# A change to a kernel

A Trainium2 kernel in raw Bass for eight cores. Each change is traced through the code before it is run; then its result is given, and at the end why.

## The inputs

From the reference program:

~~~python
D_MODEL = 2048
BATCH = 4
SEQ = 2048
DEPTH = 1
DEC_BATCH = 32
DEC_SEQ = 4
PAST_LEN = 8192
HEAD_DIM = 128
H_A = 8
H_B = 4
C_B = 128
H_M = 4
W_A = H_A * HEAD_DIM
W_B = H_B * C_B
W_M = H_M * HEAD_DIM
MIX_WIDTH = W_A + W_B + W_M
D_FF = 5632
DILATED = ((128, 1), (512, 4), (2048, 16))
WIN_MAX = 2048
BLK = 128
CHUNK = 128
N_MEM = 256
N_BUCKETS = 32
REL_MAX_DIST = WIN_MAX
EPS = 1e-6
SCALE = HEAD_DIM ** -0.5
IN_SPLITS = (W_A, 2 * W_A, 3 * W_A, 3 * W_A + W_B, 3 * W_A + 2 * W_B)
IN_WIDTH = 3 * W_A + 2 * W_B + W_M
def setup_inputs(seed: int = 0) -> dict:
    key = jax.random.key(seed)
    keys = iter(jax.random.split(key, 40))
    def nrm(shape, scale=1.0):
        return scale * jax.random.normal(next(keys), shape, jnp.float32)
    def gain(shape):
        return 1.0 + 0.05 * nrm(shape)
    w_buf = min(WIN_MAX, PAST_LEN)
    return {
        'x_prompt': nrm((BATCH, SEQ, D_MODEL)),
        'x_sample': nrm((DEC_BATCH, DEC_SEQ, D_MODEL)),
        'cache_win_k': nrm((DEPTH, DEC_BATCH, w_buf, H_A, HEAD_DIM)),
        'cache_win_v': nrm((DEPTH, DEC_BATCH, w_buf, H_A, HEAD_DIM)),
        'cache_mem_k': nrm((DEPTH, DEC_BATCH, N_MEM, H_M, HEAD_DIM)),
        'cache_mem_v': nrm((DEPTH, DEC_BATCH, N_MEM, H_M, HEAD_DIM)),
        'mem_prompt': nrm((BATCH, N_MEM, D_MODEL)),
        'rel_bias': nrm((N_BUCKETS, H_A), 0.5),
        'g_ffn1': gain((DEPTH, D_MODEL)),
        'w1_gate': nrm((DEPTH, D_MODEL, D_FF), D_MODEL ** -0.5),
        'w1_up': nrm((DEPTH, D_MODEL, D_FF), D_MODEL ** -0.5),
        'w1_down': nrm((DEPTH, D_FF, D_MODEL), D_FF ** -0.5),
        'g_mix': gain((DEPTH, D_MODEL)),
        'w_in': nrm((DEPTH, D_MODEL, IN_WIDTH), D_MODEL ** -0.5),
        'g_qa': gain((DEPTH, HEAD_DIM)),
        'g_ka': gain((DEPTH, HEAD_DIM)),
        'g_sgu': gain((DEPTH, H_B, C_B)),
        'w_sgu': nrm((DEPTH, H_B, CHUNK, CHUNK), CHUNK ** -0.5),
        'b_sgu': 1.0 + 0.1 * nrm((DEPTH, H_B, CHUNK)),
        'g_qm': gain((DEPTH, HEAD_DIM)),
        'g_mem': gain((DEPTH, D_MODEL)),
        'w_mem_kv': nrm((DEPTH, D_MODEL, 2 * W_M), D_MODEL ** -0.5),
        'g_km': gain((DEPTH, HEAD_DIM)),
        'g_mix_out': gain((DEPTH, MIX_WIDTH)),
        'w_out': nrm((DEPTH, MIX_WIDTH, D_MODEL), MIX_WIDTH ** -0.5),
        'g_ffn2': gain((DEPTH, D_MODEL)),
        'w2_gate': nrm((DEPTH, D_MODEL, D_FF), D_MODEL ** -0.5),
        'w2_up': nrm((DEPTH, D_MODEL, D_FF), D_MODEL ** -0.5),
        'w2_down': nrm((DEPTH, D_FF, D_MODEL), D_FF ** -0.5),
    }
~~~

## The kernel

This version passes the check below. Parts that the changes do not touch are left out, as marked.

~~~python
import contextlib
import numpy as np
import concourse.bass as bass
import concourse.mybir as mybir
from concourse.bass_utils import run_bass_kernel_spmd
F32 = mybir.dt.float32
BF16 = mybir.dt.bfloat16
AF = mybir.ActivationFunctionType
ALU = mybir.AluOpType
AX = mybir.AxisListType
NCORES = 8
D = 2048
# ... lines 13 to 15 left out
TP = 1024
TS = 16
T = TP + TS
# ... lines 19 to 38 left out
        self.off = off
# ... lines 40 to 55 left out
class Banks:
    def __init__(self):
        self.use = list(range(8))
        self.turn = 0
        self.n = 0
        self.count = {}
        self.holder = [None] * 8
        self.bank = {}
        self.full = {}
        self.freed = {}
    def take(self, label, by, b):
# ... lines 67 to 69 left out
        before = self.holder[b]
        self.count[by] = self.count.get(by, 0) + 1
# ... lines 72 to 75 left out
def item_parts(t):
    if t in (0, 1):
        q0, k0 = (0, 7) if t == 0 else (256, 9)
    elif t in (6, 7):
# ... lines 80 to 82 left out
    if t in (2, 3, 8, 9):
        out = []
        for i in range(2):
            r = (t % 2) * 2 + i
            half = 0 if t < 4 else 1
            for j, ct in enumerate((1, 2) if half == 0 else (3, 2)):
                out.append((i * 256 + j * 128, 128, ct * 512 + r, 4, half * 512 + r, 4))
        return out
    return [(i * 64, 64, (t - 4) * 8 + i, 16, (t - 4) * 8 + i, 16) for i in range(8)]
class Kernel:
    NW = 53000
    def __init__(self, nc, stack):
        self.nc = nc
        self.st = stack
        self.banks = Banks()
# ... lines 98 to 100 left out
    def declare(self):
        def din(name, shape):
            return self.nc.dram_tensor(name, list(shape), F32, kind="ExternalInput").ap()
        def dout(name, shape):
            return self.nc.dram_tensor(name, list(shape), F32, kind="ExternalOutput").ap()
        def dscr(name, shape, dt):
            return self.nc.dram_tensor(name, list(shape), dt).ap()
        self.xpT, self.xmT, self.memT = din("xpT", [NCH, 128, T]), din("xmT", [NCH, 128, TP]), din("memT", [NCH, 128, 256])
# ... lines 109 to 114 left out
        self.yT = dout("yT", [NCH, 128, T])
        self.o_wkT, self.o_wv = dout("o_wkT", [8, 128, TP]), dout("o_wv", [4, 8, 128, 256])
# ... lines 117 to 119 left out
        self.kvp_k, self.kvp_v = dscr("kvp_k", [8, 128, TP], BF16), dscr("kvp_v", [8, TP, 128], BF16)
        self.kvl_v = dscr("kvl_v", [8, TP, 128], BF16)
        self.mkv = dscr("mkv", [128, 2048], BF16)
        self.hscr = dscr("hscr", [NCH, 128, T], F32)
    def layout(self):
        nc, st = self.nc, self.st
        self.PS = [st.enter_context(nc.psum_tensor("ps%d" % i, [128, 512], F32))[:, :] for i in range(8)]
        self.arena = st.enter_context(nc.sbuf_tensor("arena", [128, self.NW], F32))
        def at(off):
            return Alloc(self.arena, off, self.NW)
        al = at(0)
# ... lines 131 to 134 left out
        self.RST = [al([T], F32) for _ in range(2)]
# ... lines 136 to 140 left out
        self.CATS = al([NCH, TS], BF16)
        wr_off = al.off
        self.WR = [al([NCH, 256], BF16) for _ in range(4)]
        at_wr = at(wr_off)
        self.WP = [at_wr([32, 128], BF16) for _ in range(4)]
        a_off = al.off
        self.RA = al([NCH, T], BF16)
        b_off = al.off
        self.RB = al([NCH, T], BF16)
        r_off = al.off
        self.R = al([NCH, T], F32)
        free_off = al.off
        self.ACTB, self.WD, spare = {}, {}, {}
        for p, off in (("P0", b_off), ("P1", a_off), ("P2", a_off)):
            al = at(off)
            self.ACTB[p] = al([8, T], BF16)
            self.WD[p] = [al([8, 128], BF16) for _ in range(4)]
            spare[p] = al.off
        self.XN = {"P0": self.RA, "P1": self.RB, "P2": self.RB}
        self.CAT = self.RA
        al = at(spare["P0"])
        self.memN = al([NCH, 256], BF16)
        assert al.off <= r_off
        al = at(free_off)
# ... lines 165 to 170 left out
        al = at(free_off)
        self.KS = al([8, TS], F32)
        self.vsa = al([1024], F32)
        kv_off = al.off
        self.Zp = [al([348], F32) for _ in range(6)]
        self.nb = [al([TP], BF16) for _ in range(2)]
        self.vb = [al([4, 256], BF16) for _ in range(2)]
        al = at(kv_off)
# ... lines 179 to 186 left out
        al = at(spare["P1"])
# ... lines 188 to 191 left out
        assert al.off <= b_off
        al = at(r_off)
        self.KT = al([8, 2 * TP], BF16)
        self.V1 = [al([9, 128], BF16) for _ in range(2)]
        self.V4 = [al([3, 4, 128], BF16) for _ in range(2)]
        self.V16 = [al([16, 128], BF16) for _ in range(2)]
        self.PB = [al([NPB], F32) for _ in range(2)]
# ... lines 199 to 210 stand in the diff
        self.mkT = al([4, 256], BF16)
        self.mvtok = al([2, 512], BF16)
        al = at(free_off)
        self.vf = [al([4, 256], F32) for _ in range(2)]
        self.vbf = [al([4, 256], BF16) for _ in range(2)]
        z_off = al.off
        al = at(free_off)
# ... lines 218 to 220 left out
        assert al.off <= z_off
        al = at(z_off)
        self.Z = [al([512], F32) for _ in range(6)]
        al = at(z_off)
        self.u = [al([TP], F32) for _ in range(2)]
        self.obf = [al([512], F32) for _ in range(2)]
        al = at(z_off)
        self.hb = [al([T], F32) for _ in range(2)]
    def semaphores(self):
        def sem(name):
            return self.st.enter_context(self.nc.semaphore(name))
        self.cst_in, self.const_set = sem("cst_in"), sem("const_set")
        self.psum_full = sem("psum_full")
        self.freed_by = {n: sem("freed_" + n) for n in ("act", "dve", "st", "sma", "smd")}
        self.act_freed, self.dve_freed, self.st_freed = self.freed_by["act"], self.freed_by["dve"], self.freed_by["st"]
        self.sma_freed, self.smd_freed = self.freed_by["sma"], self.freed_by["smd"]
# ... lines 237 to 255 left out
        self.mc_in, self.kt_in, self.kt2_in, self.mkv_in, self.wt_set = sem("mc_in"), sem("kt_in"), sem("kt2_in"), sem("mkv_in"), sem("wt_set")
        self.vbf_set = sem("vbf_set")
        self.vf_out, self.vbf_out = [sem("vf_out%d" % i) for i in range(2)], [sem("vbf_out%d" % i) for i in range(2)]
        self.zsq_set, self.rsv_set, self.vtok_set = sem("zsq_set"), sem("rsv_set"), sem("vtok_set")
        self.catb_set = sem("catb_set")
        self.zn_set, self.zn_out = sem("zn_set"), [sem("zn_out%d" % i) for i in range(6)]
# ... lines 262 to 265 left out
        self.catn_set, self.cats_set, self.catg_set = sem("catn_set"), sem("cats_set"), sem("catg_set")
# ... lines 267 to 286 left out
    def tables(self):
        self.plan = self.mix_plan()
        self.steps = {"P0": {}, "P1": {}, "P2": {}}
        m = self.steps["P0"]
        for j in range(8):
            m.setdefault(4 + j, []).append(("mx", j))
            m.setdefault(5 + j, []).append(("mst", j))
        m.setdefault(14, []).append(("mrs", 0))
        m.setdefault(15, []).append(("mrc", 0))
        for s in range(2):
            for j, name in enumerate(("mk", "mksq", "mkst", "mkrs", "mkn")):
                m.setdefault(17 + 5 * s + j, []).append((name, s))
            m.setdefault(28 + 2 * s, []).append(("mv", s))
        c = self.steps["P1"]
        unit, places = 0, []
        for g0, gn in FGROUPS:
            for _ in range(gn):
                unit += 2
                places.append(unit)
            for _ in range(8):
                unit += 1
                places.append(unit)
        self.n_places = len(places)
        def place(at):
            return min(i for i, v in enumerate(places) if v >= at)
        for s in range(10):
            c.setdefault(place(3 + 4 * s), []).append(("qp", s))
        k = place(3 + 4 * 9)
        for j, name in enumerate(("qz", "qsq", "qst", "qrs", "qn", "new", "newp", "newx", "newr")):
            c.setdefault(k + 1 + j, []).append((name, 0))
        first, last = unit // 2 - 8, unit - 24
        tile_at = [place(first + (last - first) * i // 84) for i in range(84)]
        for i in range(40):
            c.setdefault(tile_at[i], []).append(("kt", i))
            c.setdefault(tile_at[44 + i], []).append(("vt", i))
        for hf in range(2):
            c.setdefault(tile_at[19 + 20 * hf] + 1, []).append(("lg", hf))
            c.setdefault(tile_at[19 + 20 * hf] + 2, []).append(("lgx", hf))
        assert k + 5 < tile_at[0] and tile_at[39] + 2 < tile_at[44] and tile_at[83] + 1 < self.n_places - 8
        c.setdefault(tile_at[83] + 1, []).append(("fin", 0))
        self.tile_place = {}
        for pl, names in c.items():
# ... lines 329 to 337 left out
        def slab(key, src):
            self.slab_of[key] = len(self.slab_src)
            self.slab_src.append(src)
        for p, wgu in (("P0", self.w1gu), ("PK", None), ("P1", self.w1gu), ("X", None), ("O", None), ("P2", self.w2gu)):
            if p == "PK":
# ... lines 343 to 349 stand in the diff
                    slab((p, s), self.wout[s])
# ... lines 351 to 371 left out
    def pe(self, e):
        self.n_sq = 0
        self.n_sq_used = 0
        self.n_rstd = 0
# ... lines 376 to 378 left out
        self.sq_no, self.sq_free, self.rstd_no, self.rst_no = {}, {}, {}, {}
# ... lines 380 to 429 left out
    def free(self, e, before):
        if before is not None:
            by, count = before
            e.wait_ge(self.freed_by[by], count)
    def group(self, e, label, by, b=None):
        bank, before = self.banks.take(label, by, b)
        self.free(e, before)
        return self.PS[bank]
    def complete(self, m, label):
        m.then_inc(self.psum_full, 1)
        self.banks.n += 1
        self.banks.full[label] = self.banks.n
    def bank_of(self, label):
        return self.PS[self.banks.bank[label]]
# ... lines 444 to 456 left out
    def square_act(self, e, key, src, n):
        s = self.sq_no[key]
        if s >= 3:
            used, count = self.sq_free[s - 3]
            e.wait_ge(used, count)
# ... lines 462 to 467 left out
        for ti in range(len(tiles)):
# ... lines 469 to 504 left out
    def ffn_pe(self, e, p, tiles, norm, nxt, stat_banks):
# ... lines 506 to 511 left out
        for gi, (g0, gn) in enumerate(FGROUPS):
            for f, ti in self.units(p, gi, tiles):
# ... lines 514 to 520 left out
                for k in range(2):
                    label = (p, "gu"[k], f, ti)
# ... lines 523 to 545 left out
            for ds in range(8):
                for j in range(2):
                    d = self.wd_of[p, g0, ds * 2 + j]
                    e.wait_ge(self.wd_in[d % 4], 16 * (d // 4 + 1))
                    for ti, (t0, n) in enumerate(tiles):
                        if ds == 0 and j == 0:
                            e.wait_ge(self.dve_freed, self.banks.freed[p, "u", g0 + gn - 1, ti])
                        label = (p, "d", g0, ds * 2 + j, ti)
# ... lines 554 to 670 left out
        for ti, (t0, n) in enumerate(T3):
# ... lines 672 to 849 left out
        for ti, (t0, n) in enumerate(T2):
            self.rst_act(e, "n0", ti, t0, n)
    def rstd_act(self, e, label, n, used):
        k = self.rstd_no[label]
        r = self.rstd[k % 3][:, :n]
        if used is not None and k - self.rstd_base >= 3:
            e.wait_ge(used, k - self.rstd_base - 2)
        e.wait_ge(self.psum_full, self.banks.full[label])
        e.activation(out=r, in_=self.bank_of(label)[:, :n], func=AF.Ln, bias=self.epsc[:, 0:1], scale=1.0).then_inc(self.act_freed, 1)
        e.wait_ge(self.act_freed, self.banks.freed[label])
        e.activation(out=r, in_=r, func=AF.Exp, scale=-0.5).then_inc(self.rstd_set, 1)
    def prev_dve(self, e):
# ... lines 862 to 866 left out
        e.tensor_copy(out=self.XNS, in_=self.RA[:, :, TP:T]).then_inc(self.xns_set, 1)
# ... lines 868 to 907 left out
    def prev_sp(self, e):
        for j in range(8):
            e.wait_ge(self.sq_full, self.sq_no["n1P", 2 * j + 1, 2] + 1)
            e.dma_start(out=self.R[:, 2 * j:2 * j + 2, 0:TP], in_=self.xmT[2 * j:2 * j + 2].rearrange("c p t -> p c t")).then_inc(self.x_in[j], 16)
# ... lines 912 to 941 left out
    def smp_pe(self, e, name, i):
# ... lines 943 to 977 left out
        elif name == "kt":
# ... lines 979 to 983 left out
            K = self.tile[i % 6]
# ... lines 985 to 1054 left out
    def smp_dve(self, e, name, i):
        zq, zsr, qsh = self.zq, self.zsr[:TS, :], self.qsh
        g3 = lambda a: a.rearrange("p (g c) -> p g c", g=4)
        if name == "qz":
# ... lines 1059 to 1062 left out
            e.tensor_tensor(out=zq, in0=self.bank_of("qc")[:, 0:256].rearrange("p (a b) -> p a b", a=16),
                            in1=self.RST[1][:, TP:T].unsqueeze(1).to_broadcast([128, 16, TS]), op=ALU.mult).then_inc(self.smd_freed, 1)
# ... lines 1065 to 1107 left out
        elif name == "fin":
# ... lines 1109 to 1120 left out
            e.tensor_tensor(out=self.CATS[:, 0:8, :], in0=O[:, 0:128].rearrange("p (h q) -> p h q", h=8), in1=den[:, 0:8, :], op=ALU.mult)
            e.tensor_tensor(out=self.CATS[:, 12:16, :], in0=O[:, 128:192].rearrange("p (h q) -> p h q", h=4), in1=den[:, 8:12, :],
                            op=ALU.mult).then_inc(self.smd_freed, 1)
            e.tensor_copy(out=self.CATS[:, 8:12, :], in_=zq[:, 12:16, :]).then_inc(self.smd_freed, 1)
# ... lines 1125 to 1128 left out
    def mix_items(self):
        out = [("QM", h, ti) for h in range(4) for ti in range(2)]
        for h in range(8):
            out += [(kind, h, ti) for kind in ("K", "Q") for ti in range(2)]
        return out
    def item_slab(self, kind, h):
        return self.slab_of["X", {"QM": 16, "K": 4, "Q": 0}[kind] + h // 2]
    def mix_plan(self):
# ... lines 1137 to 1211 stand in the diff
            if kind in ("v", "w"):
                s, b = i // 8, i % 8
# ... lines 1214 to 1219 left out
                if kind == "w" and i == 0:
                    self.banks.use = [0, 1, 2]
# ... lines 1222 to 1228 left out
            elif kind == "rs":
# ... lines 1230 to 1234 left out
                self.banks.use = list(range(8))
# ... lines 1236 to 1247 left out
            elif kind == "mix":
                e.wait_ge(self.wt_set, 1)
                e.wait_ge(self.vtok_set, 2 * (i // 2 + 1))
                for ti in range(2):
                    ps = self.group(e, ("mix", i, ti), "dve")
# ... lines 1253 to 1255 left out
                    self.complete(m, ("mix", i, ti))
            elif kind == "z":
                part, h, ti = items[i]
                t0, n = T2[ti]
                q = self.item_slab(part, h)
                if ti == 0 and h % 2 == 0:
                    e.wait_ge(self.wr_in[q % 4], 16 * (q // 4 + 1))
                ps = self.group(e, ("z", i), "dve")
                for ko in range(NCH):
                    m = e.matmul(ps, lhsT=self.WR[q % 4][:, ko, (h % 2) * 128:(h % 2) * 128 + 128], rhs=XN[:, ko, t0:t0 + n],
# ... lines 1266 to 1268 left out
            elif kind == "st":
                ps = self.group(e, ("sz", i), "act")
# ... lines 1271 to 1277 stand in the diff
                e.wait_ge(self.zn_set, i + 1)
                for mt in range(2):
                    ps = self.group(e, ("ms", i, mt), "act")
                    m = e.matmul(ps, lhsT=self.mkT[:, h, mt * 128:(mt + 1) * 128], rhs=self.CAT[:, 12 + h, ti * 512:ti * 512 + 512], start=True, stop=True)
                    self.complete(m, ("ms", i, mt))
            elif kind == "mo":
# ... lines 1284 to 1289 left out
                ps = self.group(e, ("mo", i), "dve")
                for mt in range(2):
                    m = e.matmul(ps, lhsT=self.mvtok[:, mt, h * 128:(h + 1) * 128], rhs=self.Pt[(2 * i + mt) % 4], start=(mt == 0), stop=(mt == 1))
                self.complete(m, ("mo", i))
            elif kind == "a":
                self.attn_pe(e, i)
            elif kind == "cs":
                c, ti = self.early_square(i)
                n = T3[ti][1]
                label, by, over = self.square_group(i)
                first, last = c in (0, 8, 12), c in (5, 11, 15)
                if first:
                    self.group(e, label, by, 3)
                m = self.square_pe(e, ("cat", c, ti), self.bank_of(label), n, over, first, last)
# ... lines 1304 to 1311 stand in the diff
        e.wait_ge(self.dve_freed, self.banks.freed["rsx"])
        self.rstd_base = 24
        for kind, i in self.plan:
            s, b = i // 8, i % 8
            if kind == "v":
# ... lines 1317 to 1319 left out
                    e.wait_ge(self.vbf_set, 4 * (u - 1))
                e.wait_ge(self.psum_full, self.banks.full["v", s, b])
# ... lines 1322 to 1327 stand in the diff
                e.activation(out=self.zsv[:, b, :], in_=self.bank_of(("w", s, b))[:, 0:256], func=AF.Identity,
                             scale=self.rsc[:, b:b + 1]).then_inc(self.act_freed, 1)
# ... lines 1330 to 1334 left out
                e.activation(out=ssv, in_=ssv, func=AF.Exp, scale=-0.5).then_inc(self.rsv_set, 1)
            elif kind == "z":
# ... lines 1337 to 1343 stand in the diff
                        e.wait_ge(self.vf_out[j], 64)
                        e.wait_ge(self.vbf_out[j], 128)
                if i >= 2:
                    e.wait_ge(self.psum_full, self.banks.full["mo", i - 2])
# ... lines 1348 to 1350 left out
            elif kind == "mo":
                r = self.rden[i % 2]
                if i >= 2:
                    e.wait_ge(self.dve_freed, self.banks.freed["mo", i - 2])
# ... lines 1355 to 1360 left out
            elif kind == "cq":
                c, ti = self.early_square(i)
                t0, n = T3[ti]
# ... lines 1364 to 1371 stand in the diff
            elif kind == "cn":
                label = ("cm", i) if i < 3 else ("cb", i - 3)
# ... lines 1374 to 1383 stand in the diff
                e.activation(out=r, in_=r, func=AF.Exp, scale=-0.5).then_inc(self.rstd_set, 1)
    def mix_dve(self, e):
        rst = self.RST[1]
# ... lines 1387 to 1393 stand in the diff
            s, b = i // 8, i % 8
# ... lines 1395 to 1400 left out
            elif kind == "w":
# ... lines 1402 to 1404 left out
                if i in (8, 12):
                    e.wait_ge(self.vtok_set, i // 4 - 1)
# ... lines 1407 to 1409 left out
            elif kind == "wn":
                b = i % 2 * 4
                e.wait_ge(self.rsv_set, 2 * i + 2)
                e.tensor_tensor(out=self.vtok[i // 2][:, b:b + 4].rearrange("p b (g c) -> p (b g) c", g=2),
                                in0=self.zsv[:, b:b + 4].rearrange("p b (g c) -> p (b g) c", g=2),
                                in1=self.ssv[:, 2 * b:2 * b + 8].unsqueeze(2).to_broadcast([128, 8, 128]), op=ALU.mult).then_inc(self.vtok_set, 1)
            elif kind == "u":
                g, ti = i // 2, i % 2
# ... lines 1418 to 1425 stand in the diff
                e.tensor_tensor(out=self.u[g % 2][:, t0:t0 + n], in0=self.bank_of(("U", g, ti)), in1=rst[:, t0:t0 + n], op=ALU.mult).then_inc(self.dve_freed, 1)
            elif kind == "mix":
                for ti, (t0, n) in enumerate(T2):
                    label = ("mix", i, ti)
                    e.wait_ge(self.psum_full, self.banks.full[label])
                    if i:
                        e.wait_ge(self.catb_set, 2 * i + ti - 1)
                    e.scalar_tensor_tensor(out=self.obf[ti].rearrange("p (j t) -> p j t", j=4), in0=self.bank_of(label).rearrange("p (j t) -> p j t", j=4),
                                           scalar=self.cst[:, C_GSGU + i:C_GSGU + i + 1],
                                           in1=self.bsgu[:, i * 128:(i + 1) * 128].unsqueeze(1).to_broadcast([128, 4, 128]),
# ... lines 1436 to 1447 stand in the diff
                e.wait_ge(self.psum_full, self.banks.full["z", i])
                e.tensor_tensor(out=self.Z[i % 6], in0=self.bank_of(("z", i)), in1=rst[:, T2[ti][0]:T2[ti][0] + 512], op=ALU.mult).then_inc(self.dve_freed, 1)
            elif kind == "zn":
                part, h, ti = items[i]
                t0 = T2[ti][0]
                k = self.rstd_no["sz", i]
                z, r = self.Z[i % 6], self.rstd[k % 3]
                e.wait_ge(self.rstd_set, k + 1)
                if part == "QM":
# ... lines 1457 to 1467 stand in the diff
            elif kind == "mo":
                h, ti = i // 2, i % 2
                e.wait_ge(self.rdm_set, i + 1)
                e.wait_ge(self.psum_full, self.banks.full["mo", i])
# ... lines 1472 to 1478 stand in the diff
                for c in range(12, 16) if i < 3 else range(8, 12):
                    x = e.scalar_tensor_tensor(out=self.CAT[:, c, t0:t0 + n], in0=self.CAT[:, c, t0:t0 + n], scalar=self.cst[:, C_G + 32 + c:C_G + 33 + c],
                                               in1=self.rstd[k % 3][:, :n], op0=ALU.mult, op1=ALU.mult)
                x.then_inc(self.catn_set, 1)
            elif kind == "cg":
                t0, n = T3[i]
                e.wait_ge(self.psum_full, self.banks.full["ca", i])
                e.tensor_copy(out=self.RST[0][:, t0:t0 + n], in_=self.bank_of(("ca", i))[:, :n]).then_inc(self.smd_freed, 1)
                for c in range(6):
                    x = e.tensor_scalar(out=self.CAT[:, c, t0:t0 + n], in0=self.CAT[:, c, t0:t0 + n], scalar1=self.cst[:, C_G + 32 + c:C_G + 33 + c],
                                        scalar2=None, op0=ALU.mult)
                x.then_inc(self.catg_set, 1)
    def mix_sp(self, e):
# ... lines 1492 to 1510 left out
        e.dma_start(out=self.KT[:, 0:6, 0:TP], in_=self.kvp_k[0:6].rearrange("h d t -> d h t")).then_inc(self.kt_in, 16)
        self.head_sp(e, 0)
        self.head_sp(e, 1)
        items = self.mix_items()
        for i, (kind, h, ti) in enumerate(items):
# ... lines 1516 to 1524 stand in the diff
    def head_sp(self, e, h):
        i = h % 2
        if h >= 2:
            used, count = self.pt_free[10 * (h - 2) + 9]
            e.wait_ge(used, count)
# ... lines 1530 to 1539 left out
    def attn_pe(self, e, t):
        if t == 0:
            self.banks.use = [0, 1, 2, 3]
            self.act_before = self.banks.count["act"]
# ... lines 1544 to 1546 left out
        if t < 83:
            if t < 80:
                h = t // 10
                if t % 10 == 0:
                    self.head_wait(e, h)
                    e.wait_ge(self.zn_set, 8 + 4 * (h + 1))
# ... lines 1553 to 1555 left out
                for c, n, k0, ks, q0, qs in item_parts(t % 10):
                    m = e.matmul(ps[:, c:c + n], lhsT=self.KT[:, h, k0:k0 + 127 * ks + 1:ks], rhs=self.CAT[:, h, q0:q0 + (n - 1) * qs + 1:qs],
                                 start=True, stop=True)
                self.complete(m, ("s", t))
            if t >= 3:
                b = t - 3
                h, it = b // 10, b % 10
                i, half = h % 2, 0 if it < 4 else 1
                pt = self.Pt[b % 4]
                if it == 0 or it == 4:
                    e.wait_ge(self.od_zero, 2 * h + half + 1)
                e.wait_ge(self.pt_set, b + 1)
                if it not in (4, 5):
                    O, Dn = self.PS[4 + half], self.PS[6 + half]
                    for c, n, k0, ks, q0, qs in item_parts(it):
# ... lines 1571 to 1575 left out
                    q0 = item_parts(it)[0][4] - half * 512
                    for j in range(2):
                        if it in (0, 1, 6, 7):
# ... lines 1579 to 1583 left out
                    if it == 9:
# ... lines 1585 to 1590 left out
                else:
                    r0 = (it - 4) * 8
                    for hf in range(2):
# ... lines 1594 to 1599 left out
                        if hf == 0 and it == 5:
# ... lines 1601 to 1604 left out
    def attn_dve(self, e, t):
        if t == 0:
# ... lines 1607 to 1609 left out
                e.memset(self.PS[6 + half][:, :], 0.0).then_inc(self.od_zero, 1)
# ... lines 1611 to 1617 stand in the diff
                if it == 0:
# ... lines 1619 to 1623 left out
                if it in (0, 1, 6, 7):
                    c = B_1A if it == 0 else B_1B
                    e.scalar_tensor_tensor(out=tm, in0=ps, scalar=SCALE, in1=pb[:, c:c + 512], op0=ALU.mult, op1=ALU.add).then_inc(self.dve_freed, 1)
                else:
# ... lines 1628 to 1634 stand in the diff
        e.wait_ge(self.den_set, 2 * h + half + 1)
        e.tensor_tensor(out=self.CAT[:, h, half * 512:half * 512 + 512], in0=self.PS[4 + half][:, :], in1=self.rden[half], op=ALU.mult).then_inc(self.half_set, 1)
# ... lines 1637 to 1640 left out
    def attn_act(self, e, t):
        if t < 84:
            if t < 80:
                e.wait_ge(self.dve_freed, self.banks.freed["s", t])
                if t >= 4:
                    used, count = self.pt_free[t - 4]
                    e.wait_ge(used, count)
                e.activation(out=self.Pt[t % 4], in_=self.tmp[t % 2], func=AF.Exp).then_inc(self.pt_set, 1)
            for half, lag in ((0, 9), (1, 13)):
                if t >= lag and (t - lag) % 10 == 0 and (t - lag) // 10 < 8:
                    self.half_act(e, (t - lag) // 10, half)
    def half_act(self, e, h, half):
        if h == 0:
            e.wait_ge(self.dve_freed, self.banks.freed["mo", 7])
# ... lines 1655 to 1660 left out
    def late_pe(self, e):
        for ti in range(3):
            label = ("cl", ti)
            self.group(e, label, "dve")
            for c in (6, 7):
# ... lines 1666 to 1687 stand in the diff
    def out_group(self, e, m, ti, part, chunks):
        t0, n = T3[ti]
        q = self.slab_of["O", m // 2]
        if m % 2 == 0 and ti == 0 and part == "ob":
            e.wait_ge(self.wr_in[q % 4], 16 * (q // 4 + 1))
        if m == 0 and part == "ob":
            e.wait_ge(self.catn_set, 3 + ti + 1)
        ps = self.group(e, (part, m, ti), "dve")
        for ko in chunks:
            mm = e.matmul(ps[:, :n], lhsT=self.WR[q % 4][:, ko, (m % 2) * 128:(m % 2) * 128 + 128], rhs=self.CAT[:, ko, t0:t0 + n],
                          start=(ko == chunks[0]), stop=(ko == chunks[-1]))
        self.complete(mm, (part, m, ti))
        self.slab_end[q] = self.banks.n
    def out_act(self, e):
        e.wait_ge(self.half_set, 16)
        for ti, (t0, n) in enumerate(T3):
            for c in (6, 7):
                self.square_act(e, ("cat", c, ti), self.CAT[:, c, t0:t0 + n], n)
        for ti, (t0, n) in enumerate(T3):
# ... lines 1707 to 1711 left out
        for m in range(16):
            for ti, (t0, n) in enumerate(T3):
                e.wait_ge(self.hr_set, 3 * m + ti + 1)
                self.xn_act(e, "n2", m, t0, n, ti)
# ... lines 1716 to 1723 stand in the diff
            for c in (6, 7):
# ... lines 1725 to 1735 stand in the diff
        t0, n = T3[ti]
        if ti == 0:
            e.wait_ge(self.h_in[m % 2], 16 * (m // 2 + 1))
        e.wait_ge(self.psum_full, self.banks.full["ob", m, ti])
        e.tensor_tensor(out=self.R[:, m, t0:t0 + n], in0=self.bank_of(("ob", m, ti))[:, :n], in1=self.hb[m % 2][:, t0:t0 + n],
                        op=ALU.add).then_inc(self.dve_freed, 1)
# ... lines 1742 to 1753 left out
    def out_sp(self, e):
# ... lines 1755 to 1760 stand in the diff
                e.wait_ge(self.dve_freed, self.banks.freed["ob", m - 2, 2])
# ... lines 1762 to 1780 left out
def make_in_maps(inputs):
# ... lines 1782 to 1785 left out
    def gl(v):
        return v.reshape(NCH, 128).T
# ... lines 1788 to 1802 left out
    cst[:, C_GSGU:C_GSGU + 4] = g_sgu.T
    cst[:, C_GMEM:C_GMEM + 16] = gl(f("g_mem")[0])
    for i, name in enumerate(("g_ffn1", "g_mix", "g_mix_out", "g_ffn2")):
# ... lines 1806 to 1808 left out
    for t in range(4):
        for dl, dil in enumerate((1, 4, 16)):
# ... lines 1811 to 1846 left out
        for half in range(2):
# ... lines 1848 to 1856 left out
    for c in range(NCORES):
        b, half = c // 2, c % 2
        ctile = np.empty((80, 128, 1024), np.float32)
        for s in range(4):
            n = 4 * c + s
            rows = [np.arange(1920, 2048)] + [1536 + 4 * key + t for t in range(4)] + [16 * key + t for t in range(4)]
            for j, r in enumerate(rows):
# ... lines 1864 to 1868 left out
        xpT = np.concatenate([xp[b, 0:TP], xs], axis=0).T.reshape(NCH, 128, T)
# ... lines 1870 to 1888 left out
        b, half = c // 2, c % 2
# ... lines 1890 to 1908 left out
~~~

## The check

Each version is built for the chip and then run in the instruction-level simulator with its race detector on. The run must end, and the outputs must be finite and agree with the reference within bounds. A version can fail by a data race, a semaphore race, a deadlock, NaN or inf, wrong values, a read of memory that it has not written, or a refusal by the build. The simulator fills memory that was never written with NaN and refuses most reads of bytes that still belong to an earlier tile.

## Change 1, to the kernel above

~~~diff
--- before.py
+++ after.py
@@ -199,12 +199,16 @@
         self.WT = al([4, 128], BF16)
         self.bsgu = al([512], F32)
         assert al.off <= free_off
-        al = at(r_off)
+        al = at(r_off + 6 * TP)
         self.zsv = al([8, 256], F32)
+        assert al.off <= r_off + 8 * TP
+        al = at(a_off + 4 * (T // 2))
         self.vtok = [al([8, 256], BF16) for _ in range(2)]
+        assert al.off <= a_off + 8 * (T // 2)
+        al = at(a_off + 11 * (T // 2))
         self.zsq = al([256], F32)
         self.ssv = al([16], F32)
-        assert al.off <= r_off + 5 * TP
+        assert al.off <= a_off + 12 * (T // 2)
         al = at(r_off + 6 * TP)
         self.mc = al([NMC - M_TRIU], F32)
         al = at(r_off + 7 * TP)
@@ -343,7 +347,7 @@
                 for s in range(8):
                     slab((p, s), self.win[4 + s])
             elif p == "X":
-                for s in (8, 9, 10, 11, 16, 17, 4, 0, 5, 1, 6, 2, 7, 3, 14, 15, 12, 13):
+                for s in (8, 9, 10, 11, 16, 17, 4, 0, 5, 1, 14, 15, 12, 13, 6, 2, 7, 3):
                     slab((p, s), self.win[s])
             elif p == "O":
                 for s in range(8):
@@ -1137,75 +1141,91 @@
         plan, done = [], 0
         def att(n):
             nonlocal done
-            for t in range(done, min(done + n, 84)):
+            for t in range(done, min(done + n, 85)):
                 plan.append(("a", t))
-            done = min(done + n, 84)
+            done = min(done + n, 85)
+        before, behind, squares = [], [], 0
+        def add_squares():
+            nonlocal before, behind
+            for name, k in behind:
+                plan.append((name, k))
+            behind = []
+            for k in before:
+                plan.append(("cs", k))
+                if k < 24 and k % 4 == 3:
+                    plan.append(("cn", k // 4))
+                    behind.append(("cv", k // 4))
+                if k >= 24 and k % 6 == 5:
+                    behind.append(("cg", (k - 24) // 6))
+            before = []
+        def take_squares(now):
+            nonlocal before, squares
+            taken = list(range(squares, min(42, squares + now)))
+            for k in taken:
+                plan.append(("cq", k))
+            squares += len(taken)
+            return taken
+        def z_slot(i):
+            plan.append(("z", i))
+            if i not in (24, 25) and i >= 2:
+                plan.append(("st", i - 2))
+            if i not in (24, 25, 26) and i >= 3:
+                plan.append(("zn", i - 3))
         for v in range(32):
             plan.append(("v", v))
             if v == 2:
                 plan.append(("rs", 0))
-        for i in range(40):
-            plan.append(("z", i))
-            if i >= 2:
-                plan.append(("st", i - 2))
-            if i >= 3:
-                plan.append(("zn", i - 3))
+        for i in range(24):
+            z_slot(i)
             if 5 <= i < 13:
                 plan.append(("ms", i - 5))
             if 6 <= i < 14:
                 plan.append(("mo", i - 6))
             if i >= 16:
                 att(3 if i % 2 == 0 else 2)
-        squares = 0
-        def behind(k):
-            plan.append(("cs", k))
-            if k < 12 and k % 4 == 3:
-                plan.append(("cn", k // 4))
-            if 12 <= k < 30 and k % 6 == 5:
-                plan.append(("cg", (k - 12) // 6))
-            if k >= 30 and k % 4 == 1:
-                plan.append(("cn", 3 + (k - 30) // 4))
-        before = []
-        def slot_squares(now):
-            nonlocal before, squares
-            for k in before:
-                behind(k)
-            before = list(range(squares, min(42, squares + now)))
-            for k in before:
-                plan.append(("cq", k))
-            squares += len(before)
         for v in range(24):
             plan.append(("w", v) if v < 16 else ("u", v - 16))
             if v < 2:
-                plan.append(("st", 38 + v))
+                plan.append(("st", 22 + v))
             if v < 3:
-                plan.append(("zn", 37 + v))
-            slot_squares(0 if v < 3 else 1 if v < 16 else 3 if v == 16 else 2)
+                plan.append(("zn", 21 + v))
+            add_squares()
+            before = take_squares(1 if 3 <= v < 15 else 0)
             att(v % 2)
             if 5 <= v < 18 and v % 4 == 1:
                 plan.append(("wn", (v - 5) // 4))
             if v >= 19 and v % 2 == 1:
                 plan.append(("mix", (v - 19) // 2))
-        assert squares == 30
-        att(1)
-        plan.append(("mix", 3))
-        for k in range(8):
-            slot_squares(0 if k < 2 else 2)
+        for i in range(24, 40):
+            if i == 24:
+                plan.append(("mix", 3))
+            taken = take_squares(1 if 26 <= i < 38 else 0)
+            z_slot(i)
+            add_squares()
+            before = taken
+            att(1 if i < 28 else 2 if i < 30 or i % 2 else 3)
+        for j in range(20):
+            if j < 2:
+                plan.append(("st", 38 + j))
+            if j < 3:
+                plan.append(("zn", 37 + j))
+            add_squares()
+            before = take_squares(2 if 2 <= j < 11 else 0)
             att(1)
-        slot_squares(0)
-        att(84)
+            if 4 <= j < 19:
+                plan.append(("ob", j - 4))
+        att(85)
         assert squares == 42
         return plan
     def early_square(self, k):
-        if k < 12:
-            return 12 + k % 4, k // 4
-        if k < 30:
-            return (k - 12) % 6, (k - 12) // 6
-        return 8 + (k - 30) % 4, (k - 30) // 4
+        if k < 24:
+            return (12 if k < 12 else 8) + k % 4, k % 12 // 4
+        return (k - 24) % 6, (k - 24) // 6
     def square_group(self, k):
         ti = self.early_square(k)[1]
-        return (("cm", ti), "sma", 512) if k < 12 else (("ca", ti), "smd", 1024) if k < 30 else (("cb", ti), "sma", 512)
+        return (("cm", ti), "sma", 512) if k < 12 else (("cb", ti), "sma", 512) if k < 24 else (("ca", ti), "smd", 1024)
     def mix_pe(self, e):
+        self.rstd_user = {}
         XN = self.RB
         items = self.mix_items()
         for kind, i in self.plan:
@@ -1271,7 +1291,12 @@
                 m = self.square_pe(e, ("sz", i), ps, 512, 128, True, True)
                 self.complete(m, ("sz", i))
                 self.rstd_no["sz", i] = self.n_rstd
+                self.rstd_user[self.n_rstd] = (self.zn_set, i + 1)
                 self.n_rstd += 1
+            elif kind == "ob":
+                if i == 0:
+                    self.banks.use = [0, 1, 2]
+                self.out_group(e, i // 3, i % 3, "ob", range(8, 16))
             elif kind == "ms":
                 h, ti = i // 2, i % 2
                 e.wait_ge(self.mkv_in, 32)
@@ -1304,8 +1329,14 @@
                 if last:
                     self.complete(m, label)
                     if by == "sma":
+                        self.rstd_user[self.n_rstd] = (self.catn_set, ti + (1 if i < 12 else 4))
                         self.rstd_no[label] = self.n_rstd
                         self.n_rstd += 1
+    def rstd_free(self, e, label):
+        k = self.rstd_no[label] - 3
+        if k in self.rstd_user:
+            used, count = self.rstd_user[k]
+            e.wait_ge(used, count)
     def mix_act(self, e):
         e.wait_ge(self.ks_out, 32)
         e.wait_ge(self.smp_out, 16)
@@ -1322,6 +1353,9 @@
                 e.activation(out=self.vf[u % 2][:, b % 4, :], in_=self.bank_of(("v", s, b))[:, 0:256], func=AF.Identity,
                              scale=self.rsc[:, b:b + 1]).then_inc(self.act_freed, 1)
             elif kind == "w":
+                if i == 0:
+                    e.wait_ge(self.wt_set, 1)
+                    e.wait_ge(self.psum_full, self.banks.full["mo", 7])
                 if i in (8, 12):
                     e.wait_ge(self.vtok_set, i // 4 - 1)
                 e.wait_ge(self.psum_full, self.banks.full["w", s, b])
@@ -1337,7 +1371,8 @@
                 e.wait_ge(self.dve_freed, self.banks.freed["z", i])
                 self.square_act(e, ("sz", i), self.Z[i % 6], 512)
             elif kind == "st":
-                self.rstd_act(e, ("sz", i), 512, self.zn_set)
+                self.rstd_free(e, ("sz", i))
+                self.rstd_act(e, ("sz", i), 512, None)
             elif kind == "ms":
                 if i == 0:
                     for j in range(2):
@@ -1364,8 +1399,9 @@
                 if i == 0:
                     e.wait_ge(self.dve_freed, self.banks.freed["mo", 7])
                     e.wait_ge(self.cats_set, 1)
-                if i == 30:
+                if i == 12:
                     e.wait_ge(self.catb_set, 8)
+                    e.wait_ge(self.cats_set, 2)
                 if c < 6:
                     e.wait_ge(self.half_set, 2 * c + 2)
                 self.square_act(e, ("cat", c, ti), self.CAT[:, c, t0:t0 + n], n)
@@ -1374,10 +1410,7 @@
                 k = self.rstd_no[label]
                 n = T3[i % 3][1]
                 r = self.rstd[k % 3][:, :n]
-                if i == 0:
-                    e.wait_ge(self.zn_set, 40)
-                if i >= 3:
-                    e.wait_ge(self.catn_set, i - 2)
+                self.rstd_free(e, label)
                 e.wait_ge(self.psum_full, self.banks.full[label])
                 e.activation(out=r, in_=self.bank_of(label)[:, :n], func=AF.Ln, bias=self.epsc[:, 0:1], scale=1.0).then_inc(self.sma_freed, 1)
                 e.wait_ge(self.sma_freed, self.banks.freed[label])
@@ -1387,7 +1420,7 @@
         items = self.mix_items()
         k_outs = {}
         e.wait_ge(self.smp_out, 16)
-        e.tensor_copy(out=self.CAT[:, :, TP:T], in_=self.CATS).then_inc(self.cats_set, 1)
+        e.tensor_copy(out=self.CAT[:, 12:16, TP:T], in_=self.CATS[:, 12:16, :]).then_inc(self.cats_set, 1)
         e.wait_ge(self.psum_full, self.banks.full["rsx"])
         e.tensor_copy(out=self.rsc[:, 0:8], in_=self.bank_of("rsx")[:, 0:8]).then_inc(self.dve_freed, 1)
         for kind, i in self.plan:
@@ -1418,8 +1451,8 @@
                 t0, n = T2[ti]
                 if i == 0:
                     for j in range(6):
-                        e.wait_ge(self.zn_out[j], 16 * sum(1 for k, it in enumerate(items) if it[0] == "K" and k % 6 == j))
-                    e.wait_ge(self.zn_set, 40)
+                        e.wait_ge(self.zn_out[j], 16 * sum(1 for k, it in enumerate(items[:24]) if it[0] == "K" and k % 6 == j))
+                    e.wait_ge(self.zn_set, 24)
                 if g >= 2 and ti == 0:
                     e.wait_ge(self.catb_set, 2 * (g - 1))
                 e.wait_ge(self.psum_full, self.banks.full["U", g, ti])
@@ -1436,12 +1469,16 @@
                                            op0=ALU.mult, op1=ALU.add).then_inc(self.dve_freed, 1)
                     e.wait_ge(self.dve_freed, self.banks.freed[label])
                     e.tensor_tensor(out=self.CAT[:, 8 + i, t0:t0 + n], in0=self.obf[ti], in1=self.u[i % 2][:, t0:t0 + n], op=ALU.mult).then_inc(self.catb_set, 1)
+                if i == 3:
+                    e.tensor_copy(out=self.CAT[:, 0:12, TP:T], in_=self.CATS[:, 0:12, :]).then_inc(self.cats_set, 1)
             elif kind == "z":
                 part, h, ti = items[i]
                 if i == 6:
                     e.wait_ge(self.mc_in, 32)
                     e.tensor_tensor(out=self.WT, in0=self.mc[:, M_WSGU - M_TRIU:].rearrange("p (g t) -> p g t", g=4),
                                     in1=self.mc[:, 0:128].unsqueeze(1).to_broadcast([128, 4, 128]), op=ALU.mult).then_inc(self.wt_set, 1)
+                if i == 24:
+                    e.wait_ge(self.catb_set, 8)
                 if i >= 6 and items[i - 6][0] == "K":
                     k_outs[i % 6] = k_outs.get(i % 6, 0) + 16
                     e.wait_ge(self.zn_out[i % 6], k_outs[i % 6])
@@ -1457,11 +1494,15 @@
                     e.scalar_tensor_tensor(out=self.CAT[:, 12 + h, t0:t0 + 512], in0=z, scalar=self.cst[:, C_GQM:C_GQM + 1], in1=r,
                                            op0=ALU.mult, op1=ALU.mult).then_inc(self.zn_set, 1)
                 elif part == "Q":
+                    if h == 4:
+                        e.wait_ge(self.psum_full, self.banks.full["mix", 3, 1])
                     e.scalar_tensor_tensor(out=self.CAT[:, h, t0:t0 + 512], in0=z, scalar=self.cst[:, C_GQA:C_GQA + 1], in1=r,
                                            op0=ALU.mult, op1=ALU.mult).then_inc(self.zn_set, 1)
                 else:
                     if h == 0 and ti == 0:
                         e.wait_ge(self.h_out, 16 * NCH)
+                    if h == 6 and ti == 0:
+                        e.wait_ge(self.vtok_set, 4)
                     e.scalar_tensor_tensor(out=self.KT[:, h, TP + t0:TP + t0 + 512], in0=z, scalar=self.cst[:, C_GKA:C_GKA + 1], in1=r,
                                            op0=ALU.mult, op1=ALU.mult)
                     e.scalar_tensor_tensor(out=z, in0=z, scalar=self.cst[:, C_GKA:C_GKA + 1], in1=r, op0=ALU.mult, op1=ALU.mult).then_inc(self.zn_set, 1)
@@ -1472,7 +1513,9 @@
                 e.tensor_tensor(out=self.CAT[:, 12 + h, ti * 512:ti * 512 + 512], in0=self.bank_of(("mo", i)), in1=self.rden[i % 2], op=ALU.mult).then_inc(self.dve_freed, 1)
             elif kind == "a":
                 self.attn_dve(e, i)
-            elif kind == "cn":
+            elif kind == "ob":
+                self.out_b_dve(e, i // 3, i % 3)
+            elif kind == "cv":
                 t0, n = T3[i % 3]
                 k = self.rstd_no["cm" if i < 3 else "cb", i % 3]
                 e.wait_ge(self.rstd_set, k + 1)
@@ -1516,9 +1559,8 @@
             if kind == "K":
                 e.wait_ge(self.zn_set, i + 1)
                 e.dma_start(out=self.o_wkT[h, :, ti * 512:ti * 512 + 512], in_=self.Z[i % 6]).then_inc(self.zn_out[i % 6], 16)
-            if (kind, h, ti) == ("Q", 0, 1):
-                e.wait_ge(self.psum_full, self.banks.full["mo", 7])
-                e.wait_ge(self.wt_set, 1)
+            if (kind, h, ti) == ("Q", 3, 1):
+                e.wait_ge(self.vtok_set, 4)
                 e.dma_start(out=self.KT[:, 6:8, 0:TP], in_=self.kvp_k[6:8].rearrange("h d t -> d h t")).then_inc(self.kt2_in, 16)
             if kind == "K" and ti == 1 and h >= 2:
                 self.head_sp(e, h)
@@ -1611,7 +1653,7 @@
             for j in range(2):
                 e.wait_ge(self.vf_out[j], 64)
                 e.wait_ge(self.vbf_out[j], 128)
-        if t < 84:
+        if t < 85:
             if t < 80:
                 h, it = t // 10, t % 10
                 pb = self.PB[h % 2]
@@ -1628,7 +1670,7 @@
                     r, c, n = (8, B_16, 64) if it in (4, 5) else (2, B_4A if it < 4 else B_4B, 256)
                     e.scalar_tensor_tensor(out=tm.rearrange("p (r c) -> p r c", r=r), in0=ps.rearrange("p (r c) -> p r c", r=r), scalar=SCALE,
                                            in1=pb[:, c:c + n].unsqueeze(1).to_broadcast([128, r, n]), op0=ALU.mult, op1=ALU.add).then_inc(self.dve_freed, 1)
-            for half, lag in ((0, 9), (1, 13)):
+            for half, lag in ((0, 10), (1, 14)):
                 if t >= lag and (t - lag) % 10 == 0 and (t - lag) // 10 < 8:
                     self.half_dve(e, (t - lag) // 10, half)
     def half_dve(self, e, h, half):
@@ -1666,22 +1708,17 @@
                 m = self.square_pe(e, ("cat", c, ti), self.bank_of(label), T3[ti][1], 1024, c == 6, c == 7)
             self.complete(m, label)
     def out_pe(self, e):
-        self.banks.use = [0, 1, 2]
-        for ti in range(3):
-            self.out_group(e, 0, ti, "ob", range(8, 16))
         e.wait_ge(self.half_set, 16)
         for b in range(4, 8):
             self.banks.holder[b] = None
         self.norm_begin_pe(e, "n2", T3, [5, 6, 7])
         self.banks.use = [0, 1, 2, 3, 4]
         self.late_pe(e)
-        for ti in range(3):
-            self.out_group(e, 1, ti, "ob", range(8, 16))
         for m in range(16):
             for ti in range(3):
                 if m == 0 and ti == 0:
                     e.wait_ge(self.catg_set, 6)
-                if m >= 2:
+                if m >= 5:
                     self.out_group(e, m, ti, "ob", range(8, 16))
                 self.out_group(e, m, ti, "oa", range(0, 8))
                 self.norm_behind_pe(e, "n2", T3, m, ti, 3)
@@ -1716,8 +1753,6 @@
         for ti, (t0, n) in enumerate(T3):
             self.rst_act(e, "n2", ti, t0, n)
     def out_dve(self, e):
-        for ti in range(3):
-            self.out_b_dve(e, 0, ti)
         for ti, (t0, n) in enumerate(T3):
             e.wait_ge(self.psum_full, self.banks.full["cl", ti])
             e.tensor_tensor(out=self.RST[0][:, t0:t0 + n], in0=self.bank_of(("cl", ti))[:, :n], in1=self.RST[0][:, t0:t0 + n], op=ALU.add).then_inc(self.dve_freed, 1)
@@ -1725,11 +1760,9 @@
                 x = e.tensor_scalar(out=self.CAT[:, c, t0:t0 + n], in0=self.CAT[:, c, t0:t0 + n], scalar1=self.cst[:, C_G + 32 + c:C_G + 33 + c],
                                     scalar2=None, op0=ALU.mult)
             x.then_inc(self.catg_set, 1)
-        for ti in range(3):
-            self.out_b_dve(e, 1, ti)
         for m in range(16):
             for ti in range(3):
-                if m >= 2:
+                if m >= 5:
                     self.out_b_dve(e, m, ti)
                 self.out_a_dve(e, m, ti)
     def out_b_dve(self, e, m, ti):
@@ -1755,6 +1788,7 @@
         for k in range(6):
             outs = sum(1 for i, it in enumerate(self.mix_items()) if it[0] == "K" and i % 6 == k)
             e.wait_ge(self.zn_out[k], 16 * outs)
+        e.wait_ge(self.zn_set, 40)
         e.wait_ge(self.catb_set, 8)
         for m in range(16):
             if m >= 2:
~~~

### Trace

1. The diff by hunk.
 - Layout: `zsv` goes to `r_off + 6 * TP`, `vtok` to CAT chunks 4..7, `zsq`/`ssv` to CAT chunk 11.
 - Slabs: 14, 15, 12, 13 now precede 6, 2, 7, 3.
 - Plan: w, u and mix run between z 23 and z 24. Squares are reordered, `cv` is new, `ob` for m 0..4 runs inside the mix, and there are 85 attention steps.
 - PE/ACT: `rstd_user` and `rstd_free`; new waits before w 0.
 - DVE: CATS is copied in two parts. New waits guard u 0, z 24, Q head 4 and K head 6. `half_dve` lags become 10 and 14.
 - SP: the kt2 load moves to item 23; `out_sp` gains `zn_set` 40.
 - Out: ob for m<5 is dropped, and the loop starts ob at m=5.

2. Space. KT is 8·2048 bf16, or 1024 words per head. `zsv` is 2048 words, exactly heads 6 and 7. A CAT chunk is 520 words; `vtok` takes 2048 of 2080, and `zsq` plus `ssv` take 272 of 520. The asserts hold.

3. Does `zsv` overwrite `mc`, `mkT` or `mvtok`, which start at 6·TP and 7·TP? ACT at w 0 waits `wt_set` 1 (mc consumed) and the psum count of mo 7 (last read of `mvtok`, after every ms). The old h in R there was stored before zn 8, which waits `h_out`; ACT's square of z 23 follows a later DVE increment. Ordered.

4. Who refills KT heads 6 and 7? SP at item 23 waits `vtok_set` 4, so all four wn reads of `zsv` are done. DVE waits the same at K head 6, item 32. The initial `kt_in` load covers only heads 0..5. Closed.

5. `vtok` against CAT. Q heads 0..3 (items up to 23) write chunks 0..3. Q head 4 waits `full["mix", 3, 1]`, the last matmul reading `vtok`. The tail copy of chunks 0..11 follows DVE's own wait on that same count inside mix 3. `ssv`/`zsq` share chunk 11 with mix 3's output; wn 3 waited `rsv_set` 8, and PE waits for its `vtok_set` increment (count 4) before the mix 3 matmuls, whose psum count DVE waits for before it writes the chunk. The lines that write `zsq` are left out.

6. Is a tail read unwritten? cq 0 reads chunks 12..15 after `cats_set` 1. cq 12 waits `cats_set` 2 and `catb_set` 8. cq 24 and later follow it on ACT. `ob` waits `catn_set` 4, 5, 6. No early read.

7. Attention counts: slots 16..23 give 20, w gives 12 (32), slots 24..29 give 8 (40), slots 30..39 give 25 (65), and 20 tail slots give 85. `half_dve` for h=7, half 1 falls at t=84, which `t < 85` admits; ACT's half at 83 is admitted by its `t < 84`. PE does nothing at 84. `half_set` reaches 16. For the next head, PE's `od_zero` wait comes at 10h+13 and 10h+17, after 10h+10 and 10h+14.

8. Head waits: head 4 starts at t=40 in slot 30 needing `zn_set` 28, and zn 27 precedes it in that slot. Heads 5 and 6 need 32 and 36, with zn 31 and 35 in slots 34 and 38. Head 7 starts at j=5, after zn 39 at j=2. SP: `head_sp(3)` needs `pt_free[19]` (a 22, v=5), then `vtok_set` 4 at v=17. `head_sp(4)` needs a 32 in slot 24; `head_sp(7)` needs a 62 in slot 38. z 26 needs the output of item 20, issued after `head_sp(2)`'s wait on a 12. No cycle appears.

9. Square ring of three: does ACT order match PE order? ACT gives z24, z25, c(26), z26, c(27), z27. PE gives st 24 in slot 26; st 25, c(26) in slot 27; st 26, c(27) in slot 28. They are the same sequence. In slot 28 ACT's square of z 28 needs c(27) freed; PE reaches that cs after st 26 without needing ACT's Ln of st 26. No deadlock.

10. `rstd` ring: st 24 has k-3 = cm 0, user `catn_set` 1, incremented by a cv in w. A steady st i waits at nearest zn i-2 of the preceding slot, since cn's are four squares apart. `rstd_user` stores `ti+1` for cm and `ti+4` for cb, matching cv order 0..5. cs k=23 falls in slot 38 and its cv in slot 39.

11. Banks: w sets `[0, 1, 2]` and squares hold bank 3. ca 1's first cs is at j=6, after cg 0 in the same slot. Count order on `dve`: z then s in slots, a then ob in the tail, on both PE and DVE. The sma order is cm, then cb; smd is ca.

12. Squares: 12 in w, 12 in slots 26..37, 18 at j=2..10, total 42. cq for c=5 needs `half_set` 12, set at t=64 in slot 39. cg scales chunks 0..5 while heads 6 and 7 are attending, so no needed Q is scaled.

13. Does the early `ob` write live KT? m 0..4 writes R words 0..5199, KT heads 0..5. At j=4 DVE has waited for scores of t=69, so S of tile 59 is done. K head 6 starts at word 6144.

14. `hb` overlays Z: `out_sp` now waits `zn_set` 40 besides the output DMAs. u 0 waits `zn_set` 24 and the outputs of `items[:24]`; z 24 waits `catb_set` 8. These close both reuses of z_off. Item 24's DMA cannot fill u 0's counts, since zn 24 comes later on DVE.

15. Slabs: X use is w 14, 15, u 12, 13, then K/Q 6, 2, 7, 3, as listed. O0..O3 replace 6, 2, 7, 3, all read by z 39. ob m 0..4 needs only O0..O2; m=5 shares O2 and m=6 waits for O3. `slab_end` is later renewed by oa. The loader's lines are left out.

16. Removed waits: `zn_set` 40 in cn is replaced by `rstd_free`; mo 7 and `wt_set` moved from SP to ACT and reach SP through `vtok_set`. Old out-phase obs number 15 = j 4..18, matching `m >= 5`.

17. No fault was found. The riskiest access is the early R write over KT, closed by DVE's score wait at t=69 and the bound 5200 < 6144. A pass is forecast; the remaining doubt rests in left-out lines.

Verdict before the run: it passes the check (chance of passing: 83 in 100).

### Result

The version passed the check. It also gave the right result on a Trainium2 chip.

## Why change 1 passed

A near version deadlocked:

~~~text
DeadlockException: Deadlock detected!
simulate(): machine quiescent with 5 timeline(s) still parked — deadlock:
  Core 0: DVE waits for an instruction of its own.
  Core 0: DVE is stuck at I-32106 (EventSemaphore, just before kernel.py:1480): catb_set (Sem191) is 6 and must be >= 8. DVE I-32113 (TensorTensor, kernel.py:1465) would add 1, but comes 7 instructions after this wait, on the same engine; 1 more instruction would add to it.
[cut]
~~~

From that version to this one:

~~~diff
--- before.py
+++ after.py
@@ -1146,6 +1146,6 @@
             done = min(done + n, 85)
         before, behind, squares = [], [], 0
-        def slot_squares(now):
-            nonlocal before, behind, squares
+        def add_squares():
+            nonlocal before, behind
             for name, k in behind:
                 plan.append((name, k))
@@ -1158,8 +1158,12 @@
                 if k >= 24 and k % 6 == 5:
                     behind.append(("cg", (k - 24) // 6))
-            before = list(range(squares, min(42, squares + now)))
-            for k in before:
+            before = []
+        def take_squares(now):
+            nonlocal before, squares
+            taken = list(range(squares, min(42, squares + now)))
+            for k in taken:
                 plan.append(("cq", k))
-            squares += len(before)
+            squares += len(taken)
+            return taken
         def z_slot(i):
             plan.append(("z", i))
@@ -1186,5 +1190,6 @@
             if v < 3:
                 plan.append(("zn", 21 + v))
-            slot_squares(1 if 3 <= v < 15 else 0)
+            add_squares()
+            before = take_squares(1 if 3 <= v < 15 else 0)
             att(v % 2)
             if 5 <= v < 18 and v % 4 == 1:
@@ -1193,8 +1198,10 @@
                 plan.append(("mix", (v - 19) // 2))
         for i in range(24, 40):
-            z_slot(i)
             if i == 24:
                 plan.append(("mix", 3))
-            slot_squares(2 if 26 <= i < 32 else 0)
+            taken = take_squares(1 if 26 <= i < 38 else 0)
+            z_slot(i)
+            add_squares()
+            before = taken
             att(1 if i < 28 else 2 if i < 30 or i % 2 else 3)
         for j in range(20):
@@ -1203,5 +1210,6 @@
             if j < 3:
                 plan.append(("zn", 37 + j))
-            slot_squares(2 if j < 9 else 0)
+            add_squares()
+            before = take_squares(2 if 2 <= j < 11 else 0)
             att(1)
             if 4 <= j < 19:
@@ -1271,6 +1279,4 @@
                 t0, n = T2[ti]
                 q = self.item_slab(part, h)
-                if i == 34:
-                    self.banks.use = [0, 1, 2, 3]
                 if ti == 0 and h % 2 == 0:
                     e.wait_ge(self.wr_in[q % 4], 16 * (q // 4 + 1))
~~~

The place most easily broken is the new DVE wait at item 24, `e.wait_ge(self.catb_set, 8)`. It protects `u` and `obf`, which share `z_off` with `Z`.

`catb_set` gains two counts per `mix`, both from DVE itself. The w/u loop places `mix` 0, 1 and 2 at v = 19, 21 and 23, so the count there is 6. Only `mix` 3 brings 8. DVE walks `self.plan` in order, so this wait can end only if `("mix", 3)` stands before `("z", 24)`.

The passing loop does that: under `if i == 24:` comes `plan.append(("mix", 3))`, and `z_slot(i)` follows. The `mix` 3 matmuls on PE precede `z` 24 there too.

The near version called `z_slot(i)` first. Its message fits exactly: `catb_set` "is 6 and must be >= 8", and DVE I-32113 "would add 1, but comes 7 instructions after this wait, on the same engine", with one more to follow. Those two are the products of `mix` 3 for ti = 0 and 1.

The deciding rule, that an engine cannot pass its own wait to reach the increment, comes from the message together with the plan loop. The near version's other edits, to the squares and to `self.banks.use`, do not enter this message; each alone was not run.

The trace in hindsight. The forecast was right. Step 16's count of 15 holds only for the `ob` groups that moved; the old out phase had 48. Recounted: 85 attention steps, 42 squares, R words 0..5199 against 6144, and `zn_set` 28 for head 4 all hold.

The gap is in step 14. It uses "z 24 waits `catb_set` 8" to close the reuse of `z_off`, but, though step 1 puts mix between z 23 and z 24, it never asks where DVE raises the count from 6 to 8 relative to that wait. Step 8's "No cycle appears" covers the head waits, SP's `vtok_set` wait and item 20's output only. Step 17 names the KT overlay as riskiest, which is closed soundly in step 13.

Step 5 left the writer of `zsq` open and step 15 the loader; the passing simulator run and the right chip result settle both for this version. Step 15's slab order rests partly on those left-out lines.

To carry over. When a plan list drives several engines and a change adds a wait on a semaphore that the waiting engine raises itself, count the increments that stand before the wait in that engine's plan order, especially where one producing entry sits at a loop's edge.
